# A change to a kernel

A Trainium2 kernel in Tile for eight cores. Each change is traced through the code before it is run; then its result is given, and at the end why.

## The inputs

From the reference program:

~~~python
D_MODEL = 1024
BATCH = 1
SEQ = 512
DEPTH = 1
DEC_BATCH = 1
DEC_SEQ = 512
PAST_LEN = 128
PLE_DIM = 256
M_HEADS = 4
M_QK = 128
M_V = 256
M_CHUNK = 64
M_CONV = 5
A_HEADS = 8
A_NOPE = 128
A_ROPE = 64
A_V = 128
Q_LORA = 256
KV_LORA = 256
ROPE_THETA = 10000.0
Q_BLOCK = 128
D_FF = -(-(8 * D_MODEL) // (3 * 256)) * 256
EPS = 1e-6
M_QK_W = 2 * M_HEADS * M_QK
M_V_W = M_HEADS * M_V
M_GATE_W = 4 * M_HEADS
MERGE_W = 2 * D_MODEL
IN_SIZES = (M_QK_W, M_V_W, M_V_W, M_GATE_W, Q_LORA, KV_LORA, A_ROPE, MERGE_W)
IN_W = M_QK_W + 2 * M_V_W + M_GATE_W + Q_LORA + KV_LORA + A_ROPE + MERGE_W
kernel_name = "hybrid_mlstm_mla_encoder"
_drawn_inputs = setup_float32
def setup_float32(seed: int = 0) -> dict:
    key = jax.random.key(0)
    ks = jax.random.split(key, 32)
    def nrm(k, shape, scale):
        return jax.random.normal(k, shape, jnp.float32) * scale
    def gain(k, shape):
        return 1.0 + 0.05 * jax.random.normal(k, shape, jnp.float32)
    i_bias = nrm(ks[10], (DEPTH, 2 * M_HEADS), 0.1)
    f_bias = 3.0 + nrm(ks[11], (DEPTH, 2 * M_HEADS), 0.5)
    return {
        "x_prompt": nrm(ks[0], (BATCH, SEQ, D_MODEL), 1.0),
        "x_sample": nrm(ks[1], (DEC_BATCH, DEC_SEQ, D_MODEL), 1.0),
        "p_prompt": nrm(ks[2], (DEPTH, BATCH, SEQ, PLE_DIM), 1.0),
        "p_sample": nrm(ks[3], (DEPTH, DEC_BATCH, DEC_SEQ, PLE_DIM), 1.0),
        "g_mix": gain(ks[4], (DEPTH, D_MODEL)),
        "w_in": nrm(ks[5], (DEPTH, D_MODEL, IN_W), D_MODEL ** -0.5),
        "b_gate": jnp.concatenate([i_bias, f_bias], axis=-1),
        "conv_w": nrm(ks[6], (DEPTH, M_CONV, M_QK_W), M_CONV ** -0.5),
        "g_mhead": gain(ks[7], (DEPTH, M_V_W)),
        "w_mo": nrm(ks[8], (DEPTH, M_V_W, D_MODEL), M_V_W ** -0.5),
        "g_q": gain(ks[9], (DEPTH, Q_LORA)),
        "w_uq": nrm(ks[12], (DEPTH, Q_LORA, A_HEADS * (A_NOPE + A_ROPE)), Q_LORA ** -0.5),
        "g_kv": gain(ks[13], (DEPTH, KV_LORA)),
        "w_ukv": nrm(ks[14], (DEPTH, KV_LORA, A_HEADS * (A_NOPE + A_V)), KV_LORA ** -0.5),
        "w_ao": nrm(ks[15], (DEPTH, A_HEADS * A_V, D_MODEL), (A_HEADS * A_V) ** -0.5),
        "w_out": nrm(ks[16], (DEPTH, D_MODEL, D_MODEL), D_MODEL ** -0.5),
        "g_ffn": gain(ks[17], (DEPTH, D_MODEL)),
        "w_gate": nrm(ks[18], (DEPTH, D_MODEL, D_FF), D_MODEL ** -0.5),
        "w_up": nrm(ks[19], (DEPTH, D_MODEL, D_FF), D_MODEL ** -0.5),
        "w_down": nrm(ks[20], (DEPTH, D_FF, D_MODEL), D_FF ** -0.5),
        "w_ple": nrm(ks[21], (DEPTH, PLE_DIM, D_MODEL), PLE_DIM ** -0.5),
        "w_ple_gate": nrm(ks[22], (DEPTH, D_MODEL, D_MODEL), D_MODEL ** -0.5),
        "g_final": gain(ks[23], (D_MODEL,)),
    }
def setup_float32(seed=0):
    import zlib
    import numpy as np
    out = dict(_drawn_inputs(seed))
    spreads = {}
    factors = {'g_mhead': 17.293, 'g_q': 8.0, 'g_kv': 8.0, 'g_ffn': 6.006}
    for name, (base, spread) in spreads.items():
        noise = np.random.default_rng([zlib.crc32(name.encode()), seed]).standard_normal(out[name].shape)
        drawn = base * np.exp(spread * noise) if base else spread * noise
        out[name] = __import__('jax').numpy.asarray(drawn.astype(out[name].dtype))
    for name, factor in factors.items():
        out[name] = (out[name] * factor).astype(out[name].dtype)
    return out
def setup_inputs():
    return {k: jnp.asarray(v).astype(jnp.bfloat16) for k, v in setup_float32(0).items()}
~~~

## The kernel

This version passes the check below. Parts that the changes do not touch are left out, as marked.

~~~python
import math
import numpy as np
import concourse.bass as bass
from concourse import mybir
from concourse.libnrt import PhysicalAddress, get_dma_mask_from_physical, logical_to_physical_core_id
bf = mybir.dt.bfloat16
f16 = mybir.dt.float16
f32 = mybir.dt.float32
ALU = mybir.AluOpType
AF = mybir.ActivationFunctionType
AX = mybir.AxisListType
RG = [list(range(8))]
OQK, OV, OO, OG, OCQ, OKR, OGM = 0, 1024, 2048, 3072, 3088, 3600, 3664
LNC = math.log(0.25 * 128 ** -0.5)
SCALE = 192 ** -0.5
BIG = 1.0e4
NW = (5, 6, 2)
NSQ = 704
FIN = [[(1,), (2, 3), (4, 5), (6, 7)], [(1,), (2, 3), (4, 5), (6, 7)]]
def input_shard_spec():
    tok = ("core_a", "core_b", "hbm")
    grp = ("core_b", "hbm")
    return {
        "p_prompt": (None, None, tok, None),
        "p_sample": (None, None, tok, None),
        "w_uq": (None, None, grp),
        "w_ukv": (None, None, grp),
        "g_mhead": (None, grp),
    }
# ... lines 30 to 56 left out
def kernel(tc, ins, outs):
    nc = tc.nc
    V, S, G, T = nc.vector, nc.scalar, nc.gpsimd, nc.tensor
# ... lines 60 to 62 left out
    w_in = ins["w_in"][0].rearrange("(c p) n -> p c n", p=128)
    bl = lambda b: slice(b * 128, b * 128 + 128)
    def rows(n):
        return ins[n][0].rearrange("(c p) n -> p c n", p=128)
    with tc.tile_pool(name="keep", bufs=1) as kp, \
         tc.tile_pool(name="wtsa", bufs=1) as wpa, \
         tc.tile_pool(name="psum", bufs=1, space=bass.MemoryType.PSUM) as pp:
        def ps_a(shape, dt=f32):
            return pp.tile(shape, dt, name="pa", tag="pa", bufs=2)
        def ps_m(shape, dt=f32):
            return pp.tile(shape, dt, name="pm", tag="pm", bufs=2)
        def ps_f(shape, dt=f32):
            return pp.tile(shape, dt, name="pf", tag="pf", bufs=2)
        def tr_ps(shape, dt=f16):
            return pp.tile(shape, dt, name="tr", tag="tr", bufs=2)
        halfs = kp.tile([128, 8], f32, name="halfs")
        V.memset(halfs[:], -0.5)
        zer = kp.tile([128, 1], f16, name="zer")
        V.memset(zer[:], 0.0)
        lnc = kp.tile([128, 1], f32, name="lnc")
        V.memset(lnc[:], LNC)
        def rstd(out, ss, n, mul, eps):
            V.tensor_scalar(out, ss, mul, eps, ALU.mult, ALU.add)
            G.tensor_tensor(out=out, in0=out, in1=halfs[:, 0:n], op=ALU.pow)
        asp2 = tc.tile_pool(name="stA2", bufs=1, side="right")
        ap = asp2.__enter__()
        asp1 = tc.tile_pool(name="stA1", bufs=1, side="right")
        a1 = asp1.__enter__()
        asp0 = tc.tile_pool(name="stA0", bufs=1)
        a0 = asp0.__enter__()
        S.preload_act_table_set("natural_log_exp_and_others")
        x = a0.tile([128, 4, 1024], bf, name="x")
# ... lines 95 to 100 left out
        tri = kp.tile([128, 4, 128], f16, name="tri")
        S.dma_start(out=tri[:, 3], in_=tri_d[:, 384:512])
        gx = kp.tile([8, 128], bf, name="gx")
        S.dma_start(out=gx[:], in_=ins["g_mix"][0].rearrange("(c p) -> c p", p=128))
        vr = ap.tile([14, 128], bf, name="vr")
        vr2 = ap.tile([18, 128], bf, name="vr2")
        bg = ap.tile([128, 16], bf, name="bg")
        sel = ap.tile([128, 6], f32, name="sel")
        rk = ap.tile([128, 2, 128], f16, name="rk")
        rp = a0.tile([128, 2, 512], f16, name="rp")
        mk = ap.tile([128, 256], f16, name="mk")
        maskf, maskb = mk[:, 0:128], mk[:, 128:256]
        po = kp.tile([128, 256], bf, name="po")
        xo = kp.tile([128, 1024], bf, name="xo")
        wpl = kp.tile([128, 2, 1024], bf, name="wpl")
        wv = a0.tile([128, 8, 272], bf, name="wv")
        nc.sync.dma_start(out=wv[:, :, 0:256], in_=w_in[:, :, bass.ds(grp * 256 + OV, 256)])
        nc.sync.dma_start(out=wv[:, :, 256:272], in_=w_in[:, :, OG:OG + 16])
        wc = a0.tile([128, 8, 320], bf, name="wc")
        for i in range(2):
            nc.sync.dma_start(out=wc[:, 4 * i:4 * i + 4], in_=w_in[:, 4 * i:4 * i + 4, bass.ds((grp // 2) * 256 + OCQ, 320)])
        wqk = a0.tile([128, 2, 8, 128], bf, name="wqk")
# ... lines 123 to 129 left out
        wuq = ap.tile([128, 2, 384], bf, name="wuq")
        wukv = ap.tile([128, 2, 512], bf, name="wukv")
        nc.sync.dma_start(out=wuq[:], in_=ins["w_uq"][0].rearrange("(c p) n -> p c n", p=128))
        nc.sync.dma_start(out=wukv[:], in_=ins["w_ukv"][0].rearrange("(c p) n -> p c n", p=128))
        wo = a1.tile([128, 8, 256], bf, name="wo")
# ... lines 135 to 139 left out
        wgm = a1.tile([128, 2, 8, 256], bf, name="wgm")
        idb = kp.tile([128, 128], bf, name="idb")
# ... lines 142 to 146 left out
        def release(n=99):
            while parked and n:
                n -= 1
                dst, src, first = parked.pop(0)
                G.tensor_copy(dst[0:1, 0, 0:1], first)
                nc.sync.dma_start(out=dst, in_=src)
        def wtile(src, first=None, park=2):
# ... lines 154 to 159 left out
            t = wpool[j].tile([128, 8, 512], bf, name="wt", tag="wt", bufs=NW[j])
# ... lines 161 to 173 left out
        o_send = kp.tile([128, 8, 2, 64], f16, name="o_send")
        o_recv = kp.tile([128, 8, 2, 64], f16, name="o_recv")
        h_send = kp.tile([128, 8, 2, 64], f16, name="h_send")
        h_recv = kp.tile([128, 8, 2, 64], f16, name="h_recv")
        g_send = kp.tile([128, 8, 4, 64], f16, name="g_send")
        g_recv = kp.tile([128, 8, 4, 64], f16, name="g_recv")
        c_send = ap.tile([128, 3, 256], f16, name="c_send")
        c_all = a0.tile([128, 4, 3, 256], f16, name="c_all")
# ... lines 182 to 184 left out
        def a2a(out, in_, sem, then=lambda: None):
            inc = cc.remote_dma_broadcast_einops(out[:].rearrange("p r h t -> p r (h t)"), in_[:].rearrange("p s h t -> p s (h t)"),
                                                 remote_sem=sem, rearrange="R P S F -> S P R F")
            then()
            cc.wait_inc(sem, inc, acquire=[out[:]])
        order = tc.manual_schedule(engines={mybir.EngineType.PE, mybir.EngineType.DVE, mybir.EngineType.Activation, mybir.EngineType.Pool, mybir.EngineType.SP})
        order.__enter__()
        wmt = kp.tile([128, 128], f16, name="wmt")
        V.memset(wmt[:], 0.0)
        wps = ps_m([128, 128])
        def warm(n):
            for _ in range(n):
                T.matmul(wps[:], lhsT=wmt[:], rhs=wmt[:], start=True, stop=True)
        warm(28)
        G.dma_start(out=sel[:], in_=sel_d[bass.ds(grp * 128, 128), :])
        G.dma_start(out=rk[:], in_=rk_d[bass.ds((pid % 2) * 256, 256), :].rearrange("(b p) f -> p b f", b=2))
        G.dma_start(out=bg[:], in_=ins["b_gate"][0:1, :].to_broadcast([128, 16]))
        V.tensor_copy(idb[:], tri[:, 3])
        gmixv = kp.tile([128, 8], f32, name="gmixv")
        gx_ps = ps_m([128, 8], bf)
        T.transpose(gx_ps[:], gx[:], idb[0:8, 0:8])
        hT = a1.tile([128, 8, 512], f16, name="hT")
        ssx = [ap.tile([128, 2], f32, name=f"ssx{b}") for b in range(4)]
        rsx = [ap.tile([128, 1], f32, name=f"rsx{b}") for b in range(4)]
        dgx = [a0.tile([128, 128], f16, name=f"dgx{b}") for b in range(4)]
        v1 = ap.tile([128, 4, 256], f16, name="v1")
        gt = ap.tile([128, 4, 16], f32, name="gt")
        pvs, tps = {}, {}
        def square(b):
            sq = a0.tile([128, 1024], bf, name="sq")
            S.activation(out=sq[:, 0:NSQ], in_=x[:, b, 0:NSQ], func=AF.Square, scale=1.0 / 32, accum_out=ssx[b][:, 0:1])
        def square2(b):
            sq = a0.tile([128, 1024 - NSQ], bf, name="sqv")
            V.scalar_tensor_tensor(out=sq[:], in0=x[:, b, NSQ:], scalar=1.0 / 1024, in1=x[:, b, NSQ:], op0=ALU.mult, op1=ALU.mult, accum_out=ssx[b][:, 1:2])
        def rs(b):
            V.tensor_scalar(rsx[b][:], ssx[b][:, 0:1], ssx[b][:, 1:2], 1e-6, ALU.add, ALU.add)
            G.tensor_tensor(out=rsx[b][:], in0=rsx[b][:], in1=halfs[:, 0:1], op=ALU.pow)
        def diag(b, E=V):
            E.tensor_scalar(dgx[b][:], idh, rsx[b][:], 1.0, ALU.mult, ALU.mult)
        def trans(b):
            tps[b] = tr_ps([128, 4, 128], f32), (ps_a if b % 2 else ps_f)([128, 4, 128])
            for c in range(8):
                T.matmul(tps[b][c // 4][:, c % 4], lhsT=x[:, b, c * 128:c * 128 + 128], rhs=dgx[b][:], start=True, stop=True)
        def evac(b, i, act=False):
            if act:
                for c in range(4):
                    S.activation(out=hT[:, 4 * i + c, bl(b)], in_=tps[b][i][:, c], func=AF.Copy, scale=gmixv[:, 4 * i + c:4 * i + c + 1])
            else:
                V.tensor_tensor(out=hT[:, 4 * i:4 * i + 4, bl(b)], in0=tps[b][i][:], in1=gmixv[:, 4 * i:4 * i + 4].unsqueeze(2).to_broadcast([128, 4, 128]), op=ALU.mult)
        def vproj(b):
            pvs[b] = ps_m([128, 272])
            for k in range(8):
                T.matmul(pvs[b][:], lhsT=hT[:, k, bl(b)], rhs=wv[:, k], start=k == 0, stop=k == 7)
        def vevac(b):
            V.tensor_tensor(out=gt[:, b], in0=pvs[b][:, 256:272], in1=bg[:], op=ALU.add)
            S.copy(out=v1[:, b], in_=pvs[b][:, 0:256])
        for b in range(4):
            square(b)
        square2(0)
        rs(0)
        V.tensor_copy(gmixv[:], gx_ps[:])
        square2(1)
        diag(0)
        trans(0)
        rs(1)
        diag(1, G)
        warm(8)
        trans(1)
        square2(2)
        evac(0, 0)
        rs(2)
        diag(2, G)
        warm(6)
        trans(2)
        square2(3)
        rs(3)
        diag(3, G)
        evac(0, 1)
        evac(1, 1, True)
        evac(1, 0)
        warm(4)
        trans(3)
        vproj(0)
        evac(2, 0)
        evac(2, 1, True)
        evac(3, 0)
        evac(3, 1, True)
        vproj(1)
        vevac(0)
        vevac(1)
        uu = ap.tile([128, 2, 516], f16, name="uu")
        G.memset(uu[:, :, 0:2], 0.0)
        G.memset(uu[:, :, 514:516], 0.0)
        qr = ap.tile([128, 2, 512], f16, name="qr")
        G.memset(qr[:], 0.0)
        G.dma_start(out=vr[10:12], in_=ins["g_q"][0].rearrange("(c p) -> c p", p=128))
        G.dma_start(out=vr[12:14], in_=ins["g_kv"][0].rearrange("(c p) -> c p", p=128))
        G.dma_start(out=vr2[0:8], in_=ins["g_ffn"][0].rearrange("(c p) -> c p", p=128))
        G.dma_start(out=vr2[8:10], in_=ins["g_mhead"][0].rearrange("(c p) -> c p", p=128))
        G.dma_start(out=vr2[10:18], in_=ins["g_final"][:].rearrange("(c p) -> c p", p=128))
        vt = kp.tile([128, 32], f32, name="vt")
        vt_ps = tr_ps([128, 32], bf)
        cw, gffn, gmh, gfin = vt[:, 0:10], vt[:, 14:22], vt[:, 22:24], vt[:, 24:32]
        dg = a1.tile([128, 10, 128], bf, name="dg")
        def diags(r):
            for j in r:
                V.tensor_scalar(dg[:, j], idb[:], cw[:, j:j + 1], None, ALU.mult)
        ssc = ap.tile([128, 2], f32, name="ssc")
        rsc = ap.tile([128, 2], f32, name="rsc")
        pc = [ps_a([128, 320]), ps_f([128, 320])]
        for k in range(8):
            for i in range(2):
                T.matmul(pc[i][:], lhsT=hT[:, k, bass.ds((pid % 2) * 256 + 128 * i, 128)], rhs=wc[:, k], start=k == 0, stop=k == 7)
        for i in range(2):
            sq = ap.tile([128, 256], bf, name="sqh", bufs=2)
            S.activation(out=sq[:], in_=pc[i][:, 0:256], func=AF.Square, accum_out=ssc[:, i:i + 1])
        rstd(rsc[:], ssc[:], 2, 1.0 / 256, 1e-6)
        kt = ap.tile([128, 2, 2, 64], f32, name="kt")
        cn = ap.tile([128, 2, 384], f16, name="cn")
        halves = lambda t: t.rearrange("p (h f) -> p h f", h=2)
        for i in range(2):
            kr = pc[i][:, 256:320]
            V.tensor_tensor(out=kt[:, i, 0], in0=kr, in1=rk[:, i, 0:64], op=ALU.mult)
            V.tensor_tensor(out=halves(kt[:, i, 1]), in0=halves(kr)[:, ::-1], in1=halves(rk[:, i, 64:128]), op=ALU.mult)
        for i in range(2):
            V.tensor_tensor(out=cn[:, i, 256:384].rearrange("p (d f) -> p d f", d=2), in0=kt[:, i, 0].unsqueeze(1).to_broadcast([128, 2, 64]),
                            in1=kt[:, i, 1].unsqueeze(1).to_broadcast([128, 2, 64]), op=ALU.add)
        vproj(2)
        V.tensor_scalar(cn[:, 0, 0:256], pc[0][:, 0:256], rsc[:, 0:1], None, ALU.mult)
        S.activation(out=cn[:, 1, 0:256], in_=pc[1][:, 0:256], func=AF.Copy, scale=rsc[:, 1:2])
        vevac(2)
        vproj(3)
        T.transpose(vt_ps[:, 0:14], vr[:], idb[0:14, 0:14])
        T.transpose(vt_ps[:, 14:32], vr2[:], idb[0:18, 0:18])
        V.tensor_copy(vt[:], vt_ps[:])
        gc = kp.tile([128, 3], f32, name="gc")
        V.memset(gc[:, 2:3], 1.0)
        V.tensor_scalar(gc[:, 0:2], vt[:, 10:12], sel[:, 4:5], SCALE, ALU.mult, ALU.mult)
        V.scalar_tensor_tensor(out=gc[:, 0:2], in0=vt[:, 12:14], scalar=sel[:, 5:6], in1=gc[:, 0:2], op0=ALU.mult, op1=ALU.add)
        tp = tr_ps([128, 2, 3, 128])
        for i in range(2):
            for c in range(3):
                T.transpose(tp[:, i, c], cn[:, i, bl(c)], idh)
        vevac(3)
        lf = gt[:, :, 8:16]
        e1 = ap.tile([128, 4, 8], f32, name="e1")
        V.scalar_tensor_tensor(out=e1[:], in0=lf, scalar=-1.0, in1=lf, op0=ALU.mult, op1=ALU.max)
        S.activation(out=e1[:], in_=e1[:], func=AF.Exp, scale=-1.0)
        S.activation(out=e1[:], in_=e1[:], func=AF.Ln, bias=1.0)
        S.preload_act_table_set("exp_and_others")
        for i in range(2):
            V.tensor_tensor(out=c_send[:, :, bl(i)], in0=tp[:, i], in1=gc[:].unsqueeze(2).to_broadcast([128, 3, 128]), op=ALU.mult)
        def qkproj(i):
            ps = ps_f([128, 512])
            for k in range(8):
                T.matmul(ps[:], lhsT=wqk[:, i, k], rhs=hT[:, k], start=k == 0, stop=k == 7)
            S.copy(out=uu[:, i, 2:514], in_=ps[:])
        qkproj(0)
        qkproj(1)
        order.__exit__(None, None, None)
        for arm in tc.SwitchCoreId([mybir.EngineType.Pool]):
            me = arm.logical % 8
            for i in range(1, 4):
                to = me // 4 * 4 + (me + i) % 4
                dst = logical_to_physical_core_id(arm.logical - me + to, arm.node_id_4, trn_type="TRN2")
                pa = PhysicalAddress.from_phys(dst, node_id=arm.node_id_4)
                mask = get_dma_mask_from_physical(arm.pa.phys, dst)
                cc.remote_dma(c_all[:, me % 4], c_send[:], remote_sem=c_sem, pid=pa.pnc, routing_id=pa.rid, dma_engine_mask=mask)
        order = tc.manual_schedule(engines={mybir.EngineType.PE, mybir.EngineType.DVE, mybir.EngineType.Activation, mybir.EngineType.Pool, mybir.EngineType.SP})
        order.__enter__()
        V.tensor_copy(c_all[:, bass.ds(grp, 1)], c_send[:].unsqueeze(1))
        cc.wait_inc(c_sem, 48, acquire=[c_all[:]])
        held = c_send[0:1, 0, 0:1]
        G.tensor_copy(wgm[0:1, 0, 0, 0:1], held)
        nc.sync.dma_start(out=wgm[:, 0], in_=w_in[:, :, bass.ds(grp * 256 + OGM, 256)])
        nc.sync.dma_start(out=wgm[:, 1], in_=w_in[:, :, bass.ds(grp * 256 + (OGM + 1024), 256)])
        pre = []
        for wn, n in (("w_ao", 0), ("w_ao", 1), ("w_mo", 0), ("w_mo", 1), ("w_out", 0)):
            pre.append(wtile(rows(wn)[:, :, n * 512:n * 512 + 512], held))
        ahead.extend(pre)
        wukv4 = wukv[:].rearrange("p c (h t f) -> p c h t f", h=2, t=2)
        wuq4 = wuq[:].rearrange("p c (h f) -> p c h f", h=2)
        wqr = ap.tile([128, 2, 2, 2, 64], bf, name="wqr")
        G.tensor_copy(wqr[:, 0], wuq4[:, :, :, 128:192])
        for i in range(2):
            G.tensor_copy(wqr[:, 1, :, :, 32 * i:32 * i + 32], wuq4[:, :, :, 160 - 32 * i:192 - 32 * i])
        qk = ap.tile([128, 2, 512], f16, name="qk")
        def conv_mm(i):
            pcv = ps_f([128, 512])
            for j in range(5):
                T.matmul(pcv[:], lhsT=dg[:, 5 * i + j], rhs=uu[:, i, j:j + 512], start=j == 0, stop=j == 4)
            th = ap.tile([128, 512], f16, name="th", tag="t512", bufs=2)
            S.activation(out=th[:], in_=pcv[:], func=AF.Tanh, scale=0.5)
            return pcv, th
        def conv_ev(i, pt):
            V.scalar_tensor_tensor(out=qk[:, i], in0=pt[1][:], scalar=1.0, in1=pt[0][:], op0=ALU.add, op1=ALU.mult)
        V.scalar_tensor_tensor(out=lf, in0=lf, scalar=0.0, in1=e1[:], op0=ALU.min, op1=ALU.subtract)
        g4 = ap.tile([128, 4, 4, 4], f32, name="g4")
        gsel = ap.tile([128, 4, 4], f32, name="gsel")
        V.tensor_tensor(out=g4[:].rearrange("p b x h -> p (b x) h"), in0=gt[:].rearrange("p b (x h) -> p (b x) h", h=4),
                        in1=sel[:, 0:4].unsqueeze(1).to_broadcast([128, 16, 4]), op=ALU.mult)
        V.tensor_reduce(out=gsel[:].rearrange("p b x -> p (b x)"), in_=g4[:].rearrange("p b x h -> p (b x) h"), axis=AX.X, op=ALU.add)
        lfh = ap.tile([128, 2, 2, 4], f16, name="lfh")
        lfs = gsel[:, :, 2:4].rearrange("p b d -> p d b")
        V.tensor_copy(lfh[:, 0], lfs)
        V.tensor_tensor(out=lfh[:, 1], in0=lfs, in1=lfh[:, 0], op=ALU.subtract)
        diags(range(10))
        Fps = ps_m([128, 2, 4])
        for d in range(2):
            for i in range(2):
                T.matmul(Fps[:, d], lhsT=(trib if d else trif), rhs=lfh[:, i, d], start=i == 0, stop=False, skip_group_check=True)
            for n in (1, 2, 3):
                for i in range(2):
                    o, r = (slice(n, 4), slice(0, 4 - n)) if d == 0 else (slice(0, 4 - n), slice(n, 4))
                    T.matmul(Fps[:, d, o], lhsT=onesc, rhs=lfh[:, i, d, r], start=False, stop=n == 3 and i == 1, skip_group_check=True)
        Fc = ap.tile([128, 2, 4], f32, name="Fc")
        ccol = ap.tile([128, 2, 4], f32, name="ccol")
        cbc = ap.tile([128, 2, 4], f32, name="cbc")
        V.tensor_copy(Fc[:], Fps[:])
        V.tensor_tensor(out=ccol[:], in0=gsel[:, :, 0:2].rearrange("p b d -> p d b"), in1=Fc[:], op=ALU.subtract)
        chl = ap.tile([128, 2, 2, 4], f16, name="chl")
        V.tensor_copy(chl[:, 0], ccol[:])
        V.tensor_tensor(out=chl[:, 1], in0=ccol[:], in1=chl[:, 0], op=ALU.subtract)
        V.tensor_scalar(cbc[:], ccol[:], LNC, None, ALU.add)
        blk4 = lambda t: t.unsqueeze(1).to_broadcast([128, 4, 128])
        kms = []
        for d in range(2):
            km = ap.tile([128, 4, 128], f32, name="km", bufs=2)
            G.tensor_tensor(out=km[:], in0=blk4(trif if d == 0 else trib), in1=ccol[:, d].unsqueeze(2).to_broadcast([128, 4, 128]), op=ALU.mult)
            G.tensor_tensor(out=km[:], in0=km[:], in1=blk4(maskb if d else maskf), op=ALU.subtract)
            kms.append(km)
        c_of = lambda k0, k: c_all[:, k0:k0 + 2, k]
        krT = ap.tile([128, 4, 128], f16, name="krT")
        MM = [ap.tile([128, 512], f32, name=f"M{d}") for d in range(2)]
        def scan(d):
            cb = ps_m([128, 512])
            for b in range(4):
                for i in range(2):
                    T.matmul(cb[:, bl(b)], lhsT=chl[:, i, d, b:b + 1].to_broadcast([128, 128]), rhs=idh, start=i == 0, stop=i == 1)
            rv = (lambda t: t[:, ::-1]) if d else (lambda t: t[:, :])
            V.tensor_tensor_scan(out=rv(MM[d]), data0=zer[:].to_broadcast([128, 512]), data1=rv(cb), initial=0.0, op0=ALU.add, op1=ALU.max)
        emn = ap.tile([128, 4, 2], f32, name="emn")
        em = ap.tile([128, 2, 4], f32, name="em")
        ejs = []
        def dist():
            for d in range(2):
                mt = ap.tile([128, 4, 128], f32, name="mt", bufs=2)
                G.tensor_tensor(out=mt[:], in0=MM[d][:].rearrange("p (b t) -> p b t", b=4), in1=blk4(trib if d else trif), op=ALU.mult)
                G.tensor_tensor(out=kms[d][:], in0=mt[:], in1=kms[d][:], op=ALU.subtract)
            for d in range(2):
                ej = ap.tile([128, 4, 128], f32, name="mt", bufs=2)
                G.tensor_tensor(out=ej[:], in0=MM[d][:].rearrange("p (b t) -> p b t", b=4), in1=blk4(idh), op=ALU.mult)
                ejs.append(ej)
        o1 = ap.tile([128, 4, 256], f16, name="o1")
        def ogate(b):
            ps = ps_f([128, 256])
            for k in range(8):
                T.matmul(ps[:], lhsT=hT[:, k, bl(b)], rhs=wo[:, k], start=k == 0, stop=k == 7)
            yield
            S.activation(out=o1[:, b], in_=ps[:], func=AF.Tanh, scale=0.5)
            G.tensor_scalar(o1[:, b], o1[:, b], 1.0, 1.0, ALU.add, ALU.mult)
        def mgate(m):
            ps = ps_f([128, 512])
            for k in range(8):
                T.matmul(ps[:], lhsT=wgm[:, m // 2, k, bl(m % 2)], rhs=hT[:, k], start=k == 0, stop=k == 7)
                if k == 3:
                    yield
            yield
            S.activation(out=g_send[:, :, m], in_=ps[:].rearrange("p (s t) -> p s t", s=8), func=AF.Tanh, scale=0.5)
        fills = []
        def start_fill(gen):
            fills.append(gen)
        def fill(n=1):
            for _ in range(n):
                while fills:
                    try:
                        next(fills[0])
                        break
                    except StopIteration:
                        fills.pop(0)
        qn = ap.tile([128, 2, 512], f16, name="qn")
        kn = ap.tile([128, 2, 512], f16, name="kn")
        va = ap.tile([128, 4, 256], f16, name="va")
        Wd = [ap.tile([128, 4, 512], f16, name=f"W{d}") for d in range(2)]
        def wrange(d, j):
            return (0, 128 * j) if d else (128 * j + 128, 512)
        def woff(d):
            for j in range(4):
                lo, hi = wrange(d, j)
                if hi > lo:
                    S.activation(out=Wd[d][:, j, lo:hi], in_=MM[d][:, lo:hi], func=AF.Exp, scale=-1.0, bias=cbc[:, d, j:j + 1])
        def wdiag(d):
            w = Wd[d][:]
            diag = bass.AP(w.tensor, w.offset, [w.ap[0], [640, 4], [1, 128]])
            S.activation(out=diag, in_=kms[d][:], func=AF.Exp, scale=-1.0, bias=lnc[:])
        def proj2(ps_, w, dst, E, k0):
            ps = ps_([128, 512])
            for k in range(2):
                T.matmul(ps[:], lhsT=w(k), rhs=c_of(k0, k), start=k == 0, stop=k == 1)
            (E.copy if E is S else E.tensor_copy)(out=dst, in_=ps[:])
        pT = [ap.tile([128, 4, 512], f16, name="pT", tag="pT", bufs=2) for _ in range(2)]
        sps, prs, nms, tpp, pps = {}, {}, {}, {}, {}
        def att_s(i):
            h, b = i // 4, i % 4
            ps = sps[i] = ps_a([128, 512])
            T.matmul(ps[:], lhsT=qn[:, h, bl(b)], rhs=kn[:, h], start=True, stop=False)
            T.matmul(ps[:], lhsT=qr[:, h, bl(b)], rhs=krT[:], start=False, stop=True)
        def att_e(i):
            att_r(i)
            att_x(i)
        def att_r(i):
            nm = nms[i] = ap.tile([128, 3], f32, name="nm", bufs=4)
            V.reduce_max(out=nm[:, 0:1], in_=sps[i][:], axis=AX.X, negate=True)
        def att_x(i):
            nm = nms[i]
            pr = prs[i] = ap.tile([128, 512], f16, name="pr", bufs=4)
            S.activation(out=pr[:], in_=sps[i][:], func=AF.Exp, bias=nm[:, 0:1], accum_out=nm[:, 1:2])
        def att_n(i):
            V.reciprocal(nms[i][:, 2:3], nms[i][:, 1:2])
            dr = ap.tile([128, 128], f16, name="dr", bufs=3)
            V.tensor_scalar(dr[:], idh, nms[i][:, 2:3], None, ALU.mult)
            nms[i] = dr
        def att_t(i):
            tp = tpp[i] = tr_ps([128, 4, 128], f32)
            for c in range(4):
                T.matmul(tp[:, c], lhsT=prs[i][:, bl(c)], rhs=nms[i][:], start=True, stop=True)
        def att_p(i, E=None):
            if E is V:
                V.tensor_copy(pT[i // 4][:, :, bl(i % 4)], tpp[i][:])
            else:
                S.copy(out=pT[i // 4][:, :, bl(i % 4)], in_=tpp[i][:])
        def pv_mm(h):
            ps = sps["o"] = ps_a([128, 512])
            for c in range(4):
                T.matmul(ps[:], lhsT=va[:, c, h * 128:h * 128 + 128], rhs=pT[h][:, c], start=c == 0, stop=c == 3)
        def pv_ev(h):
            V.tensor_copy(o_send[:, :, h], sps["o"][:].rearrange("p (s t) -> p s t", s=8))
        def pmat(j):
            pps[j] = ps_m([128, 512])
            T.matmul(pps[j][:], lhsT=qk[:, 1, bl(j)], rhs=qk[:, 0], start=True, stop=True)
        def pmul(d, j):
            lo, hi = (0, 128 * j + 128) if d else (128 * j, 512)
            P = Wd[d][:, j, lo:hi]
            V.tensor_tensor(out=P, in0=pps[j][:, lo:hi], in1=P, op=ALU.mult)
        dab = ap.tile([128, 4, 2], f32, name="dab")
        rc = ap.tile([128, 4, 2], f32, name="rc")
        nps, hms, hhs = {}, {}, {}
        def den_mm():
            dn = nps["d"] = ps_m([128, 4, 2])
            for b in range(4):
                for d in range(2):
                    js = range(b, 4) if d else range(0, b + 1)
                    for j in js:
                        T.matmul(dn[:, b, d:d + 1], lhsT=Wd[d][:, j, bl(b)], rhs=onesc[:, 0:1], start=j == js[0], stop=j == js[-1])
        def den_ev():
            dn = nps["d"]
            V.tensor_scalar(rc[:], dn[:], -1.0, None, ALU.mult)
            V.tensor_tensor(out=dab[:], in0=rc[:], in1=dn[:], op=ALU.max)
            V.tensor_tensor(out=dab[:], in0=dab[:], in1=emn[:], op=ALU.max)
            V.reciprocal(rc[:], dab[:])
        def num(b):
            ps = nps[b] = ps_m([128, 2, 256])
            for d in range(2):
                js = range(b, 4) if d else range(0, b + 1)
                for j in js:
                    T.matmul(ps[:, d], lhsT=Wd[d][:, j, bl(b)], rhs=v1[:, j], start=j == js[0], stop=j == js[-1])
        def h_f(b):
            hms[b] = [ap.tile([128, 256], f32, name="hf", bufs=2), ap.tile([128, 256], f32, name="hm", bufs=3)]
            S.activation(out=hms[b][0][:], in_=nps[b][:, 0], func=AF.Copy, scale=rc[:, b, 0:1])
        def h_m(b):
            hf, hm = hms[b]
            V.scalar_tensor_tensor(out=hm[:], in0=nps[b][:, 1], scalar=rc[:, b, 1:2], in1=hf[:], op0=ALU.mult, op1=ALU.add)
        def h_q(b):
            ss = hhs[b] = ap.tile([128, 2], f32, name="ssh", bufs=4)
            sq = ap.tile([128, 256], bf, name="sqh", bufs=2)
            S.activation(out=sq[:], in_=hms[b][1][:], func=AF.Square, accum_out=ss[:, 0:1])
        def h_r(b):
            ss = hhs[b]
            rstd(ss[:, 1:2], ss[:, 0:1], 1, 4.0 / 256, 4e-6)
        def h_h(b):
            hh = hms[b] + [ap.tile([128, 256], f16, name="hh", bufs=2)]
            V.scalar_tensor_tensor(out=hh[2][:], in0=hh[1][:], scalar=hhs[b][:, 1:2], in1=o1[:, b], op0=ALU.mult, op1=ALU.mult)
            hms[b] = hh
        def h_t(b):
            tp = tr_ps([128, 2, 128])
            for c in range(2):
                T.transpose(tp[:, c], hms[b][2][:, bl(c)], idh)
            hhs[b] = tp
        def h_s(b):
            for c in range(2):
                V.tensor_scalar(h_send[:, 2 * b:2 * b + 2, c], hhs[b][:, c].rearrange("p (s t) -> p s t", s=2), gmh[:, c:c + 1], None, ALU.mult)
        for b in range(4):
            start_fill(ogate(b))
        for m in range(4):
            start_fill(mgate(m))
        qt = []
        for i in range(2):
            ps = (ps_f if i else ps_a)([128, 512])
            for k in range(2):
                T.matmul(ps[:], lhsT=wqr[:, i, k].rearrange("p a b -> p (a b)"), rhs=c_of(0, k), start=k == 0, stop=k == 1)
            t = ap.tile([128, 512], f16, name="qt", tag="t512", bufs=2)
            V.tensor_tensor(out=t[:], in0=ps[:], in1=rp[:, i], op=ALU.mult)
            qt.append(t)
        V.tensor_copy(krT[:].rearrange("p (a b) t -> p a (b t)", a=2), c_of(2, 2))
        for i in range(2):
            V.tensor_tensor(out=qr[64 * i:64 * i + 64, i], in0=qt[0][64 * i:64 * i + 64], in1=qt[1][64 * i:64 * i + 64], op=ALU.add)
        proj2(ps_a, lambda k: wuq4[:, k, 0, 0:128], qn[:, 0], S, 0)
        proj2(ps_f, lambda k: wukv4[:, k, 0, 0], kn[:, 0], S, 2)
        scan(0)
        def va_part(i, ps_):
            ps = ps_([128, 2, 2, 128])
            for b in range(2):
                for k in range(2):
                    T.matmul(ps[:, b], lhsT=c_all[:, 2 + i, k, bl(b)], rhs=wukv4[:, k, :, 1], start=k == 0, stop=k == 1)
            S.copy(out=va[:, 2 * i:2 * i + 2], in_=ps[:].rearrange("p b h f -> p b (h f)"))
        def slot(i, t, acts=lambda: None, E=None):
            att_n(i - 1)
            if i == 3:
                V.tensor_reduce(out=em[:, 0], in_=ejs[0][:], axis=AX.X, op=ALU.add)
            att_t(t)
            if i < 8:
                att_s(i)
                att_r(i)
            att_p(t, E)
            acts()
            if i < 8:
                att_x(i)
        va_part(0, ps_f)
        att_s(0)
        att_e(0)
        scan(1)
        dist()
        va_part(1, ps_f)
        att_s(1)
        att_e(1)
        pc0 = conv_mm(0)
        att_n(0)
        pc1 = conv_mm(1)
        conv_ev(0, pc0)
        slot(2, 0, lambda: woff(0))
        conv_ev(1, pc1)
        tr32 = lambda shape: tr_ps(shape, f32)
        proj2(tr32, lambda k: wuq4[:, k, 1, 0:128], qn[:, 1], S, 0)
        proj2(tr32, lambda k: wukv4[:, k, 1, 0], kn[:, 1], V, 2)
        asp0.__exit__(None, None, None)
        wsp2 = tc.tile_pool(name="wtsb", bufs=1, reuse_waits="tile")
        wpool.append(wsp2.__enter__())
        ahead.append(wtile(rows("w_out")[:, :, 512:1024], False))
        ahead.extend([wtile(rows(n)[:, :, 0:512], False) for n in ("w_gate", "w_up")])
        ahead.append(wtile(rows("w_gate")[:, :, 512:1024], False))
        fill()
        pmat(0)
        slot(3, 1, lambda: wdiag(0), V)
        pmat(1)
        pmul(0, 0)
        fill()
        slot(4, 2, lambda: woff(1), V)
        pmul(0, 1)
        fill()
        slot(5, 3, lambda: wdiag(1))
        pmul(1, 0)
        pmul(1, 1)
        fill()
        pmat(2)
        pv_mm(0)
        pmul(0, 2)
        pmul(1, 2)
        pv_ev(0)
        pmat(3)
        slot(6, 4)
        pmul(0, 3)
        pmul(1, 3)
        V.tensor_reduce(out=em[:, 1], in_=ejs[1][:], axis=AX.X, op=ALU.add)
        V.tensor_tensor(out=em[:], in0=em[:], in1=Fc[:], op=ALU.add)
        V.tensor_scalar(em[:], em[:], -80.0, None, ALU.max)
        S.activation(out=emn[:].rearrange("p b d -> p d b"), in_=em[:], func=AF.Exp, scale=-1.0)
        fill()
        slot(7, 5)
        den_mm()
        num(0)
        den_ev()
        h_f(0)
        fill()
        slot(8, 6)
        h_m(0)
        h_q(0)
        num(1)
        h_f(1)
        fill()
        h_r(0)
        h_m(1)
        h_q(1)
        num(2)
        att_t(7)
        att_p(7)
        h_f(2)
        h_h(0)
        h_r(1)
        fill()
        h_t(0)
        h_m(2)
        h_q(2)
        num(3)
        h_f(3)
        h_s(0)
        h_h(1)
        h_r(2)
        pv_mm(1)
        pv_ev(1)
        oh, hh_, gh = o_send[0:1, 0, 0, 0:1], h_send[0:1, 0, 0, 0:1], g_send[0:1, 0, 3, 0:1]
        ahead.append(wtile(rows("w_up")[:, :, 512:1024], [None, None, oh, oh]))
        a2a(o_recv, o_send, o_sem, release)
        h_t(1)
        h_m(3)
        h_q(3)
        fill()
        h_s(1)
        h_h(2)
# ... lines 703 to 718 left out
        wsp3 = tc.tile_pool(name="wtsc", bufs=1, side="right", reuse_waits="tile")
        wpool.append(wsp3.__enter__())
        ahead.append(wtile(rows("w_up")[:, :, 1024:1536], False))
        lsp = tc.tile_pool(name="late", bufs=1, side="right", reuse_waits="tile")
        lp = lsp.__enter__()
        HALF = [slice(0, 64), slice(64, 128)]
        def proj(wn, rhs, sink):
            w = [wtile(rows(wn)[:, :, n * 512:n * 512 + 512]) for n in range(2)]
            for a in range(2):
                ps = (ps_f if a else ps_a)([128, 8, 64])
                for m in range(8):
                    for k in range(8):
                        T.matmul(ps[:, m], lhsT=w[m // 4][:, k, bl(m % 4)], rhs=rhs(k, a), start=k == 0, stop=k == 7)
                sink(a, ps)
        mg = lp.tile([128, 8, 128], f16, name="mg", tag="mgx4")
        ma = lp.tile([128, 8, 128], f16, name="ma", tag="maxg")
        gv = g_recv[:].rearrange("p (a g) (i c) t -> p i a g c t", a=2, i=2)
        def chunk(recv, kc, a):
            return recv[:, 4 * a + kc // 2, kc % 2]
        def gated(dst, i):
            def sink(a, ps):
                V.scalar_tensor_tensor(out=dst[:, :, HALF[a]].rearrange("p (g c) t -> p g c t", c=2), in0=gv[:, i, a], scalar=1.0,
                                       in1=ps[:].rearrange("p (g c) t -> p g c t", c=2), op0=ALU.add, op1=ALU.mult)
                if i == 0:
                    V.tensor_tensor(out=mg[:, :, HALF[a]], in0=mg[:, :, HALF[a]], in1=ma[:, :, HALF[a]], op=ALU.add)
            return sink
        xT = lp.tile([128, 8, 128], f32, name="xT")
        tp = tr_ps([128, 8, 128], bf)
        for c in range(8):
            T.transpose(tp[:, c], xo[:, bl(c)], idb[:])
        V.tensor_copy(xT[:], tp[:])
        proj("w_ao", lambda k, a: chunk(o_recv, k, a), gated(ma, 1))
        proj("w_mo", lambda k, a: chunk(h_recv, k, a), gated(mg, 0))
        x2 = lp.tile([128, 8, 128], f32, name="x2")
        h2 = lp.tile([128, 8, 128], f16, name="h2")
        sq2 = lp.tile([128, 8, 128], f16, name="sq2")
        def sink_x2(a, ps):
            sl = HALF[a]
            V.scalar_tensor_tensor(out=x2[:, :, sl], in0=ps[:], scalar=0.5, in1=xT[:, :, sl], op0=ALU.mult, op1=ALU.add)
            V.tensor_tensor(out=h2[:, :, sl], in0=x2[:, :, sl], in1=gffn.unsqueeze(2).to_broadcast([128, 8, 64]), op=ALU.mult)
            S.activation(out=sq2[:, :, sl], in_=x2[:, :, sl], func=AF.Square, scale=1.0 / 32)
        proj("w_out", lambda k, a: mg[:, k, HALF[a]], sink_x2)
        r2 = lp.tile([128, 1], f32, name="r2")
        r2d = lp.tile([128, 2, 128], f16, name="r2d")
        r2f = lp.tile([128, 128], f32, name="r2f")
        rb = lp.tile([128, 128], f32, name="rb")
        def rstd2a():
            sp_ = tr_ps([128, 1], f32)
            for k in range(8):
                T.matmul(sp_[:], lhsT=sq2[:, k], rhs=tri[:, 2, 0:1], start=k == 0, stop=k == 7)
            rstd(r2[:], sp_[:], 1, 1.0, 1e-6)
            V.tensor_scalar(r2f[:], idh, r2[:], None, ALU.mult)
            V.tensor_copy(r2d[:, 0], r2f[:])
            V.tensor_tensor(out=r2d[:, 1], in0=r2f[:], in1=r2d[:, 0], op=ALU.subtract)
        def rstd2b():
            bp = tr_ps([128, 128], f32)
            for i in range(2):
                T.matmul(bp[:], lhsT=onesc, rhs=r2d[:, i], start=i == 0, stop=i == 1)
            V.tensor_copy(rb[:], bp[:])
        pTo = lp.tile([128, 2, 128], bf, name="pTo")
        pl = lp.tile([128, 8, 128], f16, name="pl")
        def ple_tr():
            tp = tr_ps([128, 2, 128], bf)
            for c in range(2):
                T.transpose(tp[:, c], po[:, bl(c)], idb[:])
            V.tensor_copy(pTo[:], tp[:])
        def ple_proj():
            for n in range(2):
                ps = ps_f([128, 4, 128])
                for m in range(4):
                    for k in range(2):
                        T.matmul(ps[:, m], lhsT=wpl[:, k, bl(4 * n + m)], rhs=pTo[:, k], start=k == 0, stop=k == 1)
                S.activation(out=pl[:, 4 * n:4 * n + 4], in_=ps[:], func=AF.Copy, scale=0.5)
        ff = lp.tile([128, 22, 128], f16, name="ff")
        xg = lp.tile([128, 8, 128], f16, name="xg", tag="maxg")
        for n in range(6):
# ... lines 795 to 797 left out
            wu = wtile(rows("w_up")[:, :, n * 512:n * 512 + wd])
            pg, pu = ps_a([128, 4, 128]), ps_m([128, 4, 128])
            for a, sl in enumerate(HALF if n == 0 else [slice(0, 128)]):
                for w, ps in ((wg, pg), (wu, pu)):
                    for m in range(nm_):
                        for k in range(8):
                            T.matmul(ps[:, m, sl], lhsT=w[:, k, bl(m)], rhs=h2[:, k, sl], start=k == 0, stop=k == 7)
                if n == 0:
                    (rstd2b if a else rstd2a)()
            if n == 1:
                ple_tr()
            if n == 2:
                ple_proj()
            rbb = rb[:].unsqueeze(1).to_broadcast([128, nm_, 128])
            gg = lp.tile([128, 4, 128], f16, name="gg", bufs=2)
            tg = lp.tile([128, 4, 128], f16, name="tg", bufs=2)
            ug = lp.tile([128, 4, 128], f16, name="ug", bufs=2)
# ... lines 815 to 822 left out
        x3 = lp.tile([128, 8, 128], f16, name="x3")
        zt = lp.tile([128, 8, 128], f16, name="zt")
        x4 = lp.tile([128, 8, 128], f16, name="x4", tag="mgx4")
        sq4 = lp.tile([128, 8, 128], f16, name="sq4")
        tg4 = lp.tile([128, 8, 128], f16, name="tg4")
        s4 = lp.tile([64, 2, 2], f32, name="s4")
        ys = [lp.tile([64, 1024], bf, name=f"y{a}") for a in range(2)]
        fin = [[lp.tile([64, len(rs), 1024], bf, name=f"fin{a}{q}") for q, rs in enumerate(FIN[a])] for a in range(2)]
        bank = lambda n: slice(4 * n, 4 * n + 4)
        def down(a, pd, n, ks, outer=False, ms=range(4)):
            mk_ = [(m, k) for k in ks for m in ms] if outer else [(m, k) for m in ms for k in ks]
            for m, k in mk_:
                T.matmul(pd[n][:, m], lhsT=wd[k // 4][:, k % 4, bl(4 * n + m)], rhs=ff[:, k, HALF[a]],
                         start=k == 0 and (m == 0 or not outer), stop=k == 21, skip_group_check=True)
        def down_ev(a, pd, n):
            V.scalar_tensor_tensor(out=x3[:, bank(n), HALF[a]], in0=pd[n][:], scalar=0.5, in1=x2[:, bank(n), HALF[a]], op0=ALU.mult, op1=ALU.add)
        def gate(a, pz, kh, ms):
            for m, out in ms:
                for k in range(4 * kh, 4 * kh + 4):
                    T.matmul(out, lhsT=wl[kh][:, k % 4, bl(m)], rhs=x3[:, k, HALF[a]],
                             start=k == 0 and m in pz, stop=k == 7, skip_group_check=True)
        def zts(a):
            V.tensor_tensor(out=zt[:, :, HALF[a]], in0=x3[:, :, HALF[a]], in1=pl[:, :, HALF[a]], op=ALU.add)
        def ple(a, pz, cuts):
            sls = [(slice(None), slice(lo, hi), HALF[a]) for lo, hi in cuts]
            def gain(lo, hi):
                V.tensor_tensor(out=xg[:, lo:hi, HALF[a]], in0=x4[:, lo:hi, HALF[a]], in1=gfin[:, lo:hi].unsqueeze(2).to_broadcast([128, hi - lo, 64]), op=ALU.mult)
            for p, sl in zip(pz, sls):
                S.activation(out=tg4[sl], in_=p, func=AF.Tanh, scale=0.5)
# ... lines 852 to 859 left out
        def token(a, tps, sp_):
            for c in range(8):
                T.matmul(sp_[:], lhsT=sq4[:, c, HALF[a]], rhs=tri[:, 2, 0:1], start=c == 0, stop=c == 7)
            for c in range(8):
                T.transpose(tps[c > 2][:, c - 3 * (c > 2)], xg[:, c, HALF[a]], idh)
        def finish(a, sp_):
            V.tensor_scalar(s4[:, a, 0:1], sp_[:], 1.0, 1e-6, ALU.mult, ALU.add)
            G.tensor_tensor(out=s4[:, a, 1:2], in0=s4[:, a, 0:1], in1=halfs[0:64, 0:1], op=ALU.pow)
        def scale(a, tps):
            S.activation(out=ys[a][:, 0:384], in_=tps[0][:].rearrange("p a b -> p (a b)"), func=AF.Copy, scale=s4[:, a, 1:2])
            V.tensor_scalar(ys[a][:, 384:1024], tps[1][:].rearrange("p a b -> p (a b)"), s4[:, a, 1:2], None, ALU.mult)
        with tc.collective(replica_groups=RG, shared_outs=[f[:] for fs in fin for f in fs], sems=sum(len(f) for f in FIN)) as fc:
            sems = [fc.sems[:len(FIN[0])], fc.sems[len(FIN[0]):]]
            def send(a):
                for arm in tc.SwitchCoreId([mybir.EngineType.Pool]):
                    me = arm.logical % 8
                    dst = logical_to_physical_core_id(arm.logical - me, arm.node_id_4, trn_type="TRN2")
                    pa = PhysicalAddress.from_phys(dst, node_id=arm.node_id_4)
                    if me == 0:
                        fc.wait_entry_barrier(synchronizes=[fin[a][0][:]])
                        continue
                    (q,) = [i for i, rs in enumerate(FIN[a]) if me in rs]
                    fc.remote_dma(fin[a][q][:, me - FIN[a][q][0]], ys[a][:], remote_sem=sems[a][q], pid=pa.pnc, routing_id=pa.rid,
                                  dma_engine_mask=get_dma_mask_from_physical(arm.pa.phys, dst))
            with tc.manual_schedule(engines={mybir.EngineType.PE, mybir.EngineType.DVE, mybir.EngineType.Activation, mybir.EngineType.Pool}):
                pd = [ps_f([128, 4, 64]) for _ in range(2)]
                for k in range(16):
                    for n in range(2):
                        down(0, pd, n, [k], True)
                for n in range(2):
                    down(0, pd, n, range(16, 22), True)
                    down_ev(0, pd, n)
                pd = [ps_f([128, 4, 64]) for _ in range(2)]
                down(1, pd, 0, range(22))
                zts(0)
# ... lines 895 to 901 left out
                ple(0, [p[:] for p in pz], [(0, 4), (4, 8)])
                sp_ = ps_m([64, 1])
                tps = [tr_ps([64, n, 128]) for n in (3, 5)]
                down(1, pd, 1, range(22), ms=(3,))
# ... lines 906 to 909 left out
                scale(0, tps)
                pz = [ps_a([128, 4, 64]), ps_a([128, 2, 64]), ps_f([128, 2, 64])]
                outm = [(m, pz[0][:, m] if m < 4 else pz[m // 2 - 1][:, m % 2]) for m in range(8)]
                for n in range(2):
# ... lines 914 to 916 left out
            with tc.manual_schedule(engines={mybir.EngineType.PE, mybir.EngineType.DVE, mybir.EngineType.Activation, mybir.EngineType.Pool}):
                ple(1, [p[:] for p in pz], [(0, 4), (4, 6), (6, 8)])
                sp_ = ps_m([64, 1])
                tps = [tr_ps([64, n, 128]) for n in (3, 5)]
                token(1, tps, sp_)
# ... lines 922 to 934 left out
~~~

## The check

Each version is built for the chip and then run in the instruction-level simulator with its race detector on. The run must end, and the outputs must be finite and agree with the reference within bounds. A version can fail by a data race, a semaphore race, a deadlock, NaN or inf, wrong values, a read of memory that it has not written, or a refusal by the build. The simulator fills memory that was never written with NaN and refuses most reads of bytes that still belong to an earlier tile. Tile gives a tile its slot at its first write; tiles of one tag take their slots in the order in which the code first writes them, while other ready work may be reordered; a deadlock over slots is found when the kernel is built.

## Change 1, to the kernel above

~~~diff
--- before.py
+++ after.py
@@ -312,8 +312,6 @@
         vproj(2)
         V.tensor_scalar(cn[:, 0, 0:256], pc[0][:, 0:256], rsc[:, 0:1], None, ALU.mult)
         S.activation(out=cn[:, 1, 0:256], in_=pc[1][:, 0:256], func=AF.Copy, scale=rsc[:, 1:2])
-        vevac(2)
-        vproj(3)
         T.transpose(vt_ps[:, 0:14], vr[:], idb[0:14, 0:14])
         T.transpose(vt_ps[:, 14:32], vr2[:], idb[0:18, 0:18])
         V.tensor_copy(vt[:], vt_ps[:])
@@ -321,10 +319,14 @@
         V.memset(gc[:, 2:3], 1.0)
         V.tensor_scalar(gc[:, 0:2], vt[:, 10:12], sel[:, 4:5], SCALE, ALU.mult, ALU.mult)
         V.scalar_tensor_tensor(out=gc[:, 0:2], in0=vt[:, 12:14], scalar=sel[:, 5:6], in1=gc[:, 0:2], op0=ALU.mult, op1=ALU.add)
+        vevac(2)
+        vproj(3)
         tp = tr_ps([128, 2, 3, 128])
         for i in range(2):
             for c in range(3):
                 T.transpose(tp[:, i, c], cn[:, i, bl(c)], idh)
+        for i in range(2):
+            V.tensor_tensor(out=c_send[:, :, bl(i)], in0=tp[:, i], in1=gc[:].unsqueeze(2).to_broadcast([128, 3, 128]), op=ALU.mult)
         vevac(3)
         lf = gt[:, :, 8:16]
         e1 = ap.tile([128, 4, 8], f32, name="e1")
@@ -332,8 +334,6 @@
         S.activation(out=e1[:], in_=e1[:], func=AF.Exp, scale=-1.0)
         S.activation(out=e1[:], in_=e1[:], func=AF.Ln, bias=1.0)
         S.preload_act_table_set("exp_and_others")
-        for i in range(2):
-            V.tensor_tensor(out=c_send[:, :, bl(i)], in0=tp[:, i], in1=gc[:].unsqueeze(2).to_broadcast([128, 3, 128]), op=ALU.mult)
         def qkproj(i):
             ps = ps_f([128, 512])
             for k in range(8):
@@ -369,8 +369,8 @@
         for i in range(2):
             G.tensor_copy(wqr[:, 1, :, :, 32 * i:32 * i + 32], wuq4[:, :, :, 160 - 32 * i:192 - 32 * i])
         qk = ap.tile([128, 2, 512], f16, name="qk")
-        def conv_mm(i):
-            pcv = ps_f([128, 512])
+        def conv_mm(i, ps_=ps_f):
+            pcv = ps_([128, 512])
             for j in range(5):
                 T.matmul(pcv[:], lhsT=dg[:, 5 * i + j], rhs=uu[:, i, j:j + 512], start=j == 0, stop=j == 4)
             th = ap.tile([128, 512], f16, name="th", tag="t512", bufs=2)
@@ -577,6 +577,7 @@
             start_fill(ogate(b))
         for m in range(4):
             start_fill(mgate(m))
+        pc0 = conv_mm(0, ps_m)
         qt = []
         for i in range(2):
             ps = (ps_f if i else ps_a)([128, 512])
@@ -588,6 +589,7 @@
         V.tensor_copy(krT[:].rearrange("p (a b) t -> p a (b t)", a=2), c_of(2, 2))
         for i in range(2):
             V.tensor_tensor(out=qr[64 * i:64 * i + 64, i], in0=qt[0][64 * i:64 * i + 64], in1=qt[1][64 * i:64 * i + 64], op=ALU.add)
+        conv_ev(0, pc0)
         proj2(ps_a, lambda k: wuq4[:, k, 0, 0:128], qn[:, 0], S, 0)
         proj2(ps_f, lambda k: wukv4[:, k, 0, 0], kn[:, 0], S, 2)
         scan(0)
@@ -617,10 +619,8 @@
         va_part(1, ps_f)
         att_s(1)
         att_e(1)
-        pc0 = conv_mm(0)
         att_n(0)
         pc1 = conv_mm(1)
-        conv_ev(0, pc0)
         slot(2, 0, lambda: woff(0))
         conv_ev(1, pc1)
         tr32 = lambda shape: tr_ps(shape, f32)
~~~

### Trace

1. Hunks in order.
   - H1 moves `vevac(2)` and `vproj(3)` below the two `vt_ps` transposes and the `gc` arithmetic. It touches tag `pm`, `gt`, `v1`, `vt`, `gc`.
   - H2/H3 move the two `c_send` multiplies from after the Ln to before `vevac(3)`. They touch `tp` (tag `tr`), `gc`, `c_send`.
   - H4 gives `conv_mm` a parameter `ps_` with default `ps_f`.
   - H5 adds `pc0 = conv_mm(0, ps_m)` before the `qt` loop. It touches tag `pm` and tag `t512`.
   - H6 adds `conv_ev(0, pc0)` after the `qr` adds.
   - H7 deletes the old `conv_mm(0)` and `conv_ev(0, pc0)` after `att_e(1)`.

2. H1, tag `pm`, bufs=2. Does `vproj(3)` still find a slot? The projections run pvs[0], pvs[1], pvs[2], pvs[3]; pvs[2] takes the slot freed by `vevac(0)`, and pvs[3] the one freed by `vevac(1)`. Both evacuations are issued before `vproj(2)`. The later `vevac(2)` is not needed by `vproj(3)`, so nothing circles. On PE the `vt_ps` transposes now come first. They need `vr`, `vr2` and `idb`, none of which depends on pvs[3].

3. H2/H3. Who writes what the moved multiplies read? `tp` is filled by six transposes printed directly above, and `gc` columns 0:2 and 2:3 are written before `vevac(2)`. `cn[:, 1, 0:256]` comes from the ScalarE copy above, and `cn[:, :, 256:384]` from the earlier DVE add. `tp` follows `vt_ps` on tag `tr`, and `V.tensor_copy(vt[:], vt_ps[:])` precedes it on DVE. One PSUM tensor input (`tp`) plus SBUF `gc` is a legal VectorE pair. `lf` and `e1` still follow `vevac(3)`. Nothing here fails.

4. H5, operands. `dg` columns 0..4 are written by `diags(range(10))`, above. `uu[:, 0, 2:514]` comes from `qkproj(0)`, and the pads from the two memsets. So the five matmuls for i=0 read written bytes. Is a `pm` bank free? After pvs[3] comes Fps (slot of pvs[2]), then pcv (slot of pvs[3], freed by `vevac(3)`). Next is cb of `scan(0)` in Fps's slot, freed by `V.tensor_copy(Fc[:], Fps[:])`. Then cb of `scan(1)` takes pcv's slot, freed by `conv_ev(0, pc0)`, which is issued before `scan(1)`. The PSUM side closes, provided `conv_ev(0)` can run.

5. H5, the SBUF tile inside `conv_mm`: `th = ap.tile([128, 512], f16, name="th", tag="t512", bufs=2)`. The loop below it uses `t = ap.tile([128, 512], f16, name="qt", tag="t512", bufs=2)`. Same pool and same tag, so two slots serve both. In the old order qt0 and qt1 took slots 0 and 1, the two `qr` adds ended their use, and only then did th0 and th1 come.
   New order by first write:
   - th0, ScalarE Tanh: slot 0.
   - qt0, DVE multiply: slot 1.
   - qt1, DVE multiply: third tile; needs slot 0 or slot 1 back.

6. Can either slot come back before qt1's multiply?
   - Slot 0 (th0): its last reader is in `conv_ev(0, pc0)`, `in0=pt[1][:]`, a DVE instruction placed after the `qr` adds.
   - Slot 1 (qt0): its last readers are the two adds `in0=qt[0][64 * i:64 * i + 64]`, DVE instructions placed after the loop, and each also reads qt1.

7. Might the order on DVE change so that `conv_ev(0)` runs first? The region lies under the second `tc.manual_schedule(...)`, whose engine set holds `mybir.EngineType.DVE`, and no printed `order.__exit__` comes between its entry and this code. DVE therefore keeps the written order: qt0 multiply, qt1 multiply, `krT` copy, two `qr` adds, `conv_ev(0)`. The Trainium skill's PSUM page describes the VectorE queue as strict FIFO, so the chip would not pass a blocked instruction either. The qt1 multiply waits for th0's release, th0's release waits for `conv_ev(0)`, and `conv_ev(0)` sits behind the qt1 multiply. Reordering the adds would not help, because they read qt1 itself. The cycle closes on every schedule.

8. H6/H7, the rest. `qk[:, 0]` is first needed by `pmat(0)`, well after both places. `pc1 = conv_mm(1)` would be the fourth `t512` tile, after all of these, and adds no separate fault. Tanh follows `S.preload_act_table_set("exp_and_others")`, a set the skill's ScalarE page lists with tanh, so the earlier Tanh is sound. The left-out lines hold no printed `t512` use and cannot shorten th0's life, since its reader is printed.

9. Weighing. The moved `c_send` and `vproj(3)` lines hold, and so do the PSUM banks. The `t512` ring is asked for three simultaneously live tiles with two slots, the third request standing on DVE ahead of the only releases. That is certain and is met when slots are assigned, so the forecast is a deadlock over slots found at the build.

Verdict before the run: it deadlocks (chance of passing: 3 in 100).

### Result

The version deadlocked.

~~~text
concourse.bass_interp.DeadlockException: Deadlock detected!
Tile qt_2127 (needed by I-2128, InstTensorTensor from kernel.py::587) is waiting for a slot of tag 't512' of pool 'stA2' (bufs=2); all of that tag's slots are held by qt_2122, th_2117.
If the tiles on a line above must be live at the same time, raise bufs= for their tag or give some of them another tag.
Core 0, ins I-2129, InstTensorCopy from kernel.py::589 deadlocked waiting for instruction I-2128, InstTensorTensor from kernel.py::587 to start in instruction I-2129
Core 0, ins I-2130, InstTensorTensor from kernel.py::591 deadlocked waiting for instruction I-2128, InstTensorTensor from kernel.py::587 to complete in instruction I-2130
Core 0, ins I-2130, InstTensorTensor from kernel.py::591 deadlocked waiting for instruction I-2129, InstTensorCopy from kernel.py::589 to start in instruction I-2130
Core 0, ins I-2131, InstTensorTensor from kernel.py::591 deadlocked waiting for instruction I-2128, InstTensorTensor from kernel.py::587 to complete in instruction I-2131
Core 0, ins I-2131, InstTensorTensor from kernel.py::591 deadlocked waiting for instruction I-2130, InstTensorTensor from kernel.py::591 to start in instruction I-2131
Core 0, ins I-2132, InstTensorScalarPtr from kernel.py::380 deadlocked waiting for instruction I-2131, InstTensorTensor from kernel.py::591 to start in instruction I-2132
Core 0, ins I-2150, InstTensorScalarPtr from kernel.py::425 deadlocked waiting for instruction I-2132, InstTensorScalarPtr from kernel.py::380 to start in instruction I-2150
Core 0, ins I-2159, InstMatmult from kernel.py::491 deadlocked waiting for instruction I-2130, InstTensorTensor from kernel.py::591 to complete in instruction I-2159
Core 0, ins I-2159, InstMatmult from kernel.py::491 deadlocked waiting for instruction I-2129, InstTensorCopy from kernel.py::589 to complete in instruction I-2159
Core 0, ins I-2161, InstTensorReduce from kernels/tile_o
~~~

## Trying a fix

Steps 5 to 7 found it: `qt_2127`, written by I-2128, is qt1; `th_2117` and `qt_2122` are th0 and qt0; I-2132 is `conv_ev(0, pc0)`. The repair must put th0's last read before I-2128 on DVE. Moving that call needs no third slot.

~~~diff
--- before.py
+++ after.py
@@ -579,4 +579,5 @@
             start_fill(mgate(m))
         pc0 = conv_mm(0, ps_m)
+        conv_ev(0, pc0)
         qt = []
         for i in range(2):
@@ -590,5 +591,4 @@
         for i in range(2):
             V.tensor_tensor(out=qr[64 * i:64 * i + 64, i], in0=qt[0][64 * i:64 * i + 64], in1=qt[1][64 * i:64 * i + 64], op=ALU.add)
-        conv_ev(0, pc0)
         proj2(ps_a, lambda k: wuq4[:, k, 0, 0:128], qn[:, 0], S, 0)
         proj2(ps_f, lambda k: wukv4[:, k, 0, 0], kn[:, 0], S, 2)
~~~

th0 is now read out before the `qt` loop, so qt1 takes its slot, and th1 takes qt0's after the `qr` adds. `conv_ev(0, pc0)` needs only `pcv`, th0 and `qk`, none of which waits for later DVE work. The `pm` bank returns earlier, and no space is added. The remaining risk is a fault elsewhere in the change, hidden so far; the traced moves of `vproj(3)` and `c_send` look sound, so a pass is likely. Chance of passing: 92 in 100.

The patched version passed the check.

The pass confirms that, with th0 read out before the `qt` loop, two slots are enough for tag `t512`, in the simulator; the patched version was not run on a chip. It cures the fault and keeps the early convolution. Its price is an added order: both `qt` multiplies now stand behind `conv_ev(0, pc0)` on DVE, and so behind the Tanh. The word "must" in the try is too strong: a separate tag for `th` or a third slot would also break the cycle, at the price of SBUF space.

## Why change 1 failed

Tiles of one tag share its `bufs` slots, and a slot returns only after its tile's last access, for th and qt here the last reader; the message names the two tiles that still held theirs. Under `manual_schedule` a release written behind the waiting first write on the same listed engine cannot come first. Before the change, `conv_mm(0)` ran after `att_e(1)`, when both `qt` tiles had had their last reader, so two slots were enough.

On a chip. The build stops while the instructions are being ordered, so no program exists and nothing reaches a chip.

The trace in hindsight. The forecast was right. Steps 5 to 7 decided it: three tiles requested in the order th0, qt0, qt1, with the releases behind the third request and DVE bound to the written order. Step 7's sentence "The cycle closes on every schedule" claims too much. The cycle holds for the written DVE order, which the manual schedule fixes; `conv_ev(0, pc0)` does not depend on qt1, and the patch passes by placing it first.

Step 7 found no schedule exit by reading printed lines, and the blocked chain in the message agrees with it. Step 8's remark on left-out lines was not needed for the verdict. The patched version keeps the moved `vproj(3)`, the `c_send` multiplies and `conv_mm(0, ps_m)`. Its pass is consistent with steps 2 to 4 and 8 on those lines, though no run tested each hunk alone.

To carry over. When a helper's call is moved earlier under a manual schedule, list the tagged tiles it allocates inside and count which tiles of that tag are live between its write and its last reader. If the count exceeds `bufs` and every release that could free a slot stands behind the waiting write, in the same engine's order or through a dependency on that write, the slots deadlock.
